# A change to a kernel

A Trainium2 kernel in Tile for eight cores. Each change is traced through the code before it is run; then its result is given, and at the end why.

## The inputs

From the reference program:

~~~python
D_MODEL = 1024
BATCH = 1
SEQ = 512
DEPTH = 1
CHUNK = 64
HEAD_DIM = 64
N_BRANCH = 4
BRANCH_WIDTH = D_MODEL // N_BRANCH
CONV_WIDTH = 3
SC_WIDTH = BRANCH_WIDTH
SB_HEADS = BRANCH_WIDTH // HEAD_DIM
SB_WIDTH = SB_HEADS * HEAD_DIM
SB_BLOCK = 128
RW_HEADS = BRANCH_WIDTH // HEAD_DIM
RW_WIDTH = RW_HEADS * HEAD_DIM
RW_DECAY_LORA = 64
RW_A_LORA = 64
RW_GATE_LORA = 128
RW_GN_EPS = 64e-5
RW_DECAY_SCALE = math.exp(-0.5)
SG_GROUPS = 4
SG_WIDTH = BRANCH_WIDTH
SG_GROUP_WIDTH = SG_WIDTH // SG_GROUPS
SG_CHUNK = 128
D_FF = ((8 * D_MODEL // 3 + 127) // 128) * 128
RMS_EPS = 1e-6
LN_EPS = 1e-5
SC_OFF = 0
SB_OFF = SC_OFF + 3 * SC_WIDTH
RW_OFF = SB_OFF + 3 * SB_WIDTH
RW_COLS = 3 * RW_WIDTH + RW_DECAY_LORA + RW_A_LORA + RW_GATE_LORA
SG_OFF = RW_OFF + RW_COLS
GATE_OFF = SG_OFF + 2 * SG_WIDTH
IN_COLS = GATE_OFF + N_BRANCH * D_MODEL
kernel_name = "hybrid_gated_parallel_streaming_encoder"
~~~

## The kernel

This version passes the check below. Parts that the changes do not touch are left out, as marked.

~~~python
from concourse import mybir
import concourse.bass as bass
import numpy as np
import ml_dtypes
AF = mybir.ActivationFunctionType
ALU = mybir.AluOpType
BF = mybir.dt.bfloat16
F32 = mybir.dt.float32
I32 = mybir.dt.int32
G8 = [list(range(8))]
def input_shard_spec():
    hd = ("core_a", "core_b")
    return {
        "rw_w0": (None, hd), "rw_a0": (None, hd), "rw_k_k": (None, hd), "rw_k_a": (None, hd),
        "rw_gn_g": (None, hd), "rw_gn_b": (None, hd), "rw_r_k": (None, hd, None),
        "sc_conv_w": (None, None, hd), "rw_w2": (None, None, hd), "rw_a2": (None, None, hd),
        "rw_g2": (None, None, hd), "sc_out": (None, None, hd), "sb_out": (None, None, hd),
        "rw_out": (None, None, hd), "sg_out": (None, None, hd),
    }
def _consts():
    p = np.arange(128)[:, None]
    a = p % 64
# ... lines 23 to 60 left out
def kernel(tc, ins, outs):
# ... lines 62 to 69 left out
    V, A, P, T, SP = nc.vector, nc.scalar, nc.gpsimd, nc.tensor, nc.sync
# ... lines 71 to 75 left out
    with tc.sbuf_pool(name="sb", bufs=1) as pool:
        MAIN = ("w_o", "w_u", "w_d", "evA", "evB", "evD", "evK", "evV", "evS", "evM", "mt", "gfn", "gfin", "xr",
                "pf", "wsc", "wsg", "wsb", "wrw", "hT", "cb", "cf", "cI", "nhalf", "dmy")
        XS = ("xt0", "xt1", "xh", "jk", "xn0", "xn1", "xnh")
        YS = ("aT", "ath", "akp", "acr", "aat", "gth", "mg0", "mg1", "mg2", "mg3", "mga1", "mga3")
# ... lines 81 to 86 left out
        def tl(shape, dt, name, tag=None, bufs=1):
            if not late[0] and any(name.startswith(m) for m in MAIN):
                p_ = pool
            elif name in XS:
                p_ = poolX
            elif name in YS:
                p_ = poolY[0]
            else:
                p_ = cur[0]
            if tag is None:
                return p_.tile(shape, dt, name=name)
            return p_.tile(shape, dt, name=name, tag=tag, bufs=bufs)
        xt = [tl([128, 1024], BF, f"xt{i}") for i in range(2)]
        xh = tl([2, 1024], BF, "xh")
        p128 = tl([10, 128], BF, "p128")
        p64 = tl([7, 64], BF, "p64")
        p64b = tl([6, 64], BF, "p64b")
        pgb = tl([4, 256], BF, "pgb")
        flg = tl([128, 1], F32, "flg")
        cI = tl([128, 128], BF, "cI")
        cb = tl([128, cb_np.shape[1] - 128], BF, "cb")
        cf = tl([128, 448], F32, "cf")
        nhalf = tl([128, 4], F32, "nhalf")
        V.memset(nhalf[:], -0.5)
        dmy0 = tl([128, 1], F32, "dmy0")
        A.activation(dmy0[:], nhalf[:, 0:1], AF.Tanh)
        A.dma_start(out=p128[2:10, :], in_=ins["mix_norm_g"][0].rearrange("(r c) -> r c", c=128))
        A.dma_start(out=cI[:], in_=cb_t[:, 0:128])
        A.dma_start(out=p128[0:2, :], in_=ins["rw_mu"][0, 768:1024].rearrange("(r c) -> r c", c=128))
        for n_, r_ in (("rw_w0", 3), ("rw_a0", 4), ("rw_k_k", 5), ("rw_k_a", 6)):
            P.dma_start(out=p64[r_:r_ + 1, :], in_=ins[n_][:, :])
        for i in range(2):
            SP.dma_start(out=xt[i][:], in_=ins["x"][0, bass.ds(s * 256 + i * 128, 128), :])
        SP.dma_start(out=xh[:], in_=ins["x"][0, bass.ds(s * 254, 2), :])
        SP.dma_start(out=p64[0:3, :], in_=ins["rw_mu"][0, 0:768].rearrange("(g c) -> g c", g=3)[:, bass.ds(h * 64, 64)])
        def C(k):
            o, n = off[k]
            return cI[:] if k == "ident" else cb[:, o - 128:o - 128 + n]
# ... lines 125 to 131 left out
        def ld64(dst, base, g):
            SP.dma_start(out=dst[:, :, g, :], in_=wv[:, :, bass.ds(base + g * 256 + h * 64, 64)])
# ... lines 134 to 155 left out
        w_g = tl([128, 8, 4, 256], BF, "w_g")
        def ld_g(b_):
            SP.dma_start(out=w_g[:, :, b_, :], in_=wv[:, :, bass.ds(3072 + b_ * 1024 + h * 256, 256)])
        ld_g(0)
        mneg = tl([128, 1024], BF, "mneg")
# ... lines 161 to 194 left out
        for hf in range(2):
# ... lines 196 to 198 left out
        def bulk_load(out_, in_):
            d = SP.dma_start(out=out_, in_=in_)
            if len(bulk) >= 3:
                tc.add_manual_dep(d.ins, bulk[-3].ins.name,
                                  mybir.DependencyInfo(mybir.DependencyClass.Sync, mybir.DependencyReason.DATA), reason="pace")
            bulk.append(d)
        w_o = tl([128, 8, 1024], BF, "w_o")
# ... lines 206 to 215 left out
        def load_wd(m_):
            w_ = 128 if m_ < 2 else 96
            t_ = tl([w_, 8, 1024], BF, f"w_d{m_}")
            for q_ in range(8):
                bulk_load(t_[:, q_, :], wdv[m_ * 128:m_ * 128 + w_, q_, :])
            w_d.append(t_)
# ... lines 222 to 230 left out
        evM = tl([128, 8, 128], BF, "evM")
        mt = tl([128, 8, 2, 64], BF, "mt")
        P.memset(mt[:], 0.0)
        psctx = tc.psum_pool(name="ps", bufs=1)
        pp = psctx.__enter__()
        def pst(shape, dt, tag, bufs):
            return pp.tile(shape, dt, tag=tag, bufs=bufs, name=tag)
        ET = mybir.EngineType
# ... lines 239 to 248 left out
        def small_params():
            V.tensor_scalar(out=om128[:], in0=q128[:, 0:2], scalar1=-1.0, scalar2=1.0, op0=ALU.mult, op1=ALU.add)
            V.tensor_scalar(out=om64[:], in0=q64[:, 0:3], scalar1=-1.0, scalar2=1.0, op0=ALU.mult, op1=ALU.add)
            V.tensor_scalar(out=hwa[:], in0=q64[:, 3:5], scalar1=0.5, scalar2=None, op0=ALU.mult)
            V.tensor_scalar(out=hka[:, 0:1], in0=q64[:, 6:7], scalar1=0.5, scalar2=None, op0=ALU.mult)
            V.tensor_scalar(out=hka[:, 1:2], in0=q64[:, 6:7], scalar1=-0.5, scalar2=1.0, op0=ALU.mult, op1=ALU.add)
        hgb = tl([128, 8], F32, "hgb")
        def late_params():
            prb = pst([128, 6], BF, "tp", 1)
            T.transpose(prb[0:64, :], p64b[:], ident[0:6, 0:6])
            T.transpose(prb[64:128, :], p64b[:], ident[0:6, 0:6])
            V.tensor_copy(q64[:, 7:13], prb[:])
            pgt = pst([128, 2, 4], BF, "tp", 1)
            for j_ in range(2):
                T.transpose(pgt[:, j_, :], pgb[:, j_ * 128:j_ * 128 + 128], ident[0:4, 0:4])
            V.tensor_scalar(out=hgb[:].rearrange("p (b j) -> p j b", j=2), in0=pgt[:], scalar1=0.5, scalar2=None, op0=ALU.mult)
        def rsq_pool(dst, src, add, n):
            np_ = src.shape[0]
            t_ = cur[0].tile([128, 4], F32, name="rt", tag="rt", bufs=2)
            P.tensor_scalar(out=t_[0:np_, 0:n], in0=src, scalar1=1.0, scalar2=float(add), op0=ALU.mult, op1=ALU.add)
            P.tensor_tensor(out=dst, in0=t_[0:np_, 0:n], in1=nhalf[0:np_, 0:n], op=ALU.pow)
# ... lines 270 to 273 left out
        def junk():
            return tl([128, 1024], BF, "jk", "jk", 2)
        V.scalar_tensor_tensor(out=junk()[:], in0=xt[0][:], scalar=1.0, in1=xt[0][:], op0=ALU.mult, op1=ALU.mult, accum_out=ss[0][:])
        A.activation(junk()[:], xt[1][:], AF.Square, accum_out=ss[1][:])
        A.activation(junk()[0:2, :], xh[:], AF.Square, accum_out=ss[2][0:2, :])
        pwm = pst([128, 512], F32, "pj", 2)
        def warm(n, w, src):
            for _ in range(n):
                T.matmul(pwm[:, 0:src.shape[-1]], lhsT=w, rhs=src, start=True, stop=True)
        warm(4, xt[0][:, 0:128], xt[0][:, 0:512])
        T.transpose(pr[:, 0:10], p128[:], ident[0:10, 0:10])
        T.transpose(pr[0:64, 10:17], p64[:], ident[0:7, 0:7])
        T.transpose(pr[64:128, 10:17], p64[:], ident[0:7, 0:7])
        warm(6, xt[1][:, 0:128], xt[1][:, 0:512])
        xn = [tl([128, 1024], BF, f"xn{i}") for i in range(2)]
        xnh = tl([2, 1024], BF, "xnh")
        for i in range(2):
            rsq_pool(rs[i][:], ss[i][:], EPS1, 1)
        rsq_pool(rs[2][0:2, :], ss[2][0:2, :], EPS1, 1)
        P.tensor_scalar(out=rs[2][0:2, :], in0=rs[2][0:2, :], scalar1=flg[0:2, :], scalar2=None, op0=ALU.mult)
        V.tensor_scalar(out=xn[0][:], in0=xt[0][:], scalar1=rs[0][:], scalar2=None, op0=ALU.mult)
        V.tensor_scalar(out=g32[:], in0=pr[:, 2:10], scalar1=32.0, scalar2=None, op0=ALU.mult)
        V.tensor_copy(q128[:, 0:2], pr[:, 0:2])
        V.tensor_copy(q64[:, 0:7], pr[:, 10:17])
        V.tensor_scalar(out=xn[1][:], in0=xt[1][:], scalar1=rs[1][:], scalar2=None, op0=ALU.mult)
        ph = pst([128, 8, 2], BF, "tp", 1)
        pts = []
        for i in range(2):
            pt = pst([128, 8, 128], BF, "rw", 2)
            for k in range(8):
                T.transpose(pt[:, k, :], xn[i][:, k * 128:k * 128 + 128], ident)
            pts.append(pt)
        for i in range(2):
            pt = pts[i]
            c0 = 2 + 128 * i
            for k in range(3):
                A.activation(hT[:, k, c0:c0 + 128], pt[:, k, :], AF.Copy, scale=g32[:, k:k + 1])
            V.tensor_tensor(out=hT[:, 3:8, c0:c0 + 128], in0=pt[:, 3:8, :],
                            in1=g32[:, 3:8].unsqueeze(2).to_broadcast([128, 5, 128]), op=ALU.mult)
# ... lines 313 to 316 left out
        V.tensor_tensor(out=hT[:, :, 0:2], in0=ph[:], in1=g32[:].unsqueeze(2).to_broadcast([128, 8, 2]), op=ALU.mult)
# ... lines 318 to 321 left out
        def proj128(w, col, c0, n, tag, bufs):
            ps = pst([128, n], F32, tag, bufs)
            for k in range(8):
                T.matmul(ps[:], lhsT=w[:, k, col:col + 128], rhs=hT[:, k, c0:c0 + n], start=(k == 0), stop=(k == 7))
            return ps
        def projPC(w, g, c0, n, tag, bufs):
            ps = pst([128, n], F32, tag, bufs)
            for k in range(8):
                for j in range(2):
                    T.matmul(ps[64 * j:64 * j + 64, :], lhsT=w[:, k, g, :], rhs=hT[:, k, c0 + 128 * j:c0 + 128 * j + n],
                             start=(k == 0), stop=(k == 7))
            return ps
# ... lines 334 to 336 left out
        def lerp_a(ps, n, om, name):
            t1 = tl([128, n], F32, name + "t", "lt%d" % n, 2)
            A.activation(t1[:], ps[:, 1:n + 1], AF.Copy, scale=om)
            return t1
        def lerp_b(ps, t1, n, mu, dt, name):
            z = tl([128, n], dt, name)
            V.scalar_tensor_tensor(out=z[:], in0=ps[:, 0:n], scalar=mu, in1=t1[:], op0=ALU.mult, op1=ALU.add)
            return z
        def v2(t):
            return t[:].rearrange("p (a b) -> p a b", a=2)
        def q4(fn):
            for i in range(2):
                for j in range(2):
                    fn(i, slice(64 * j, 64 * j + 64))
        def bc2(ap, n=64):
            return ap.unsqueeze(1).to_broadcast([128, 2, n])
        st_ = {}
        def proj_half(ps, w, g, c0, n, hf):
            for k in range(4 * hf, 4 * hf + 4):
                for j in range(2):
                    T.matmul(ps[64 * j:64 * j + 64, :], lhsT=w[:, k, g, :], rhs=hT[:, k, c0 + 128 * j:c0 + 128 * j + n],
                             start=(k == 0), stop=(k == 7))
        def mm8(ps, lf, rf, hf):
            for k in range(4 * hf, 4 * hf + 4):
                T.matmul(ps[:], lhsT=lf(k), rhs=rf(k), start=(k == 0), stop=(k == 7))
        def branch_a():
            ps_c = pst([128, 130], F32, "pj", 2)
            proj_half(ps_c, w_a, 1, 0, 130, 0)
            yield
            proj_half(ps_c, w_a, 1, 0, 130, 1)
            yield
            cs = tl([128, 130], F32, "cs")
            A.copy(cs[:], ps_c[:])
            ps_x = pst([128, 130], F32, "pj", 2)
            proj_half(ps_x, w_a, 2, 0, 130, 0)
            yield
            proj_half(ps_x, w_a, 2, 0, 130, 1)
            yield
            cx = tl([128, 130], F32, "cx")
            V.tensor_tensor(out=cx[:], in0=ps_x[:], in1=cs[:], op=ALU.mult)
            ps_b = pst([128, 130], F32, "tp", 1)
            proj_half(ps_b, w_a, 0, 0, 130, 0)
            yield
            proj_half(ps_b, w_a, 0, 0, 130, 1)
            ca = tl([128, 128], F32, "ca")
            P.tensor_scalar(out=ca[:], in0=cx[:, 2:130], scalar1=q64[:, 12:13], scalar2=None, op0=ALU.mult)
            yield
            cb2 = tl([128, 128], F32, "cb2")
            V.scalar_tensor_tensor(out=cb2[:], in0=cx[:, 1:129], scalar=q64[:, 11:12], in1=ca[:], op0=ALU.mult, op1=ALU.add)
            yield
            cc3 = tl([128, 128], F32, "cc3")
            V.scalar_tensor_tensor(out=cc3[:], in0=cx[:, 0:128], scalar=q64[:, 10:11], in1=cb2[:], op0=ALU.mult, op1=ALU.add)
            yield
            ya_ = tl([64, 256], BF, "ya_")
            for j in range(2):
                J = slice(64 * j, 64 * j + 64)
                V.tensor_tensor(out=ya_[:, 128 * j:128 * j + 128], in0=ps_b[J, 2:130], in1=cc3[J, :], op=ALU.mult)
            yield
            cc.remote_dma_broadcast_einops(evA[:], ya_[:], remote_sem=semA, repeat="R p f -> S p R f")
            cc.wait_inc(semA, 16, acquire=[evA[:]])
            yield
        def branch_d():
            GC = float(np.sqrt(2 / np.pi))
            hd = tl([128, 8, 128], BF, "hd")
            P.tensor_copy(hd[:], hT[:, :, bass.ds(2 + hh * 128, 128)])
            yield
            ps_sv = pst([128, 256], F32, "pj", 2)
            for hf in range(2):
                mm8(ps_sv, lambda k: hd[:, k, :], lambda k: w_sv[:, k, :], hf)
# ... lines 406 to 415 left out
            yield
            ps_su = pst([128, 128], F32, "pj", 2)
            for hf in range(2):
                mm8(ps_su, lambda k: w_su[:, k, :], lambda k: hd[:, k, :], hf)
# ... lines 420 to 427 left out
            tv = tl([128, 256], F32, "gvt")
            A.activation(tv[:], av[:], AF.Tanh, scale=GC)
            P.tensor_scalar(out=au[:], in0=au[:], scalar1=0.044715, scalar2=1.0, op0=ALU.mult, op1=ALU.add)
            P.tensor_tensor(out=au[:], in0=au[:], in1=zu[:], op=ALU.mult)
# ... lines 432 to 434 left out
            tu = tl([128, 128], F32, "gut")
            A.activation(tu[:], au[:], AF.Tanh, scale=GC)
            yield
            bs_ = tl([128, 6], F32, "bs_")
# ... lines 439 to 446 left out
            yield
            vn = tl([128, 128], F32, "vn")
            V.tensor_scalar(out=vn[:], in0=gv[:, bass.ds(gp * 128, 128)], scalar1=ba_[:, 0:1], scalar2=rv[:], op0=ALU.subtract, op1=ALU.mult)
            yield
            vn2 = tl([128, 128], F32, "vn2")
            P.tensor_tensor(out=vn2[:], in0=vn[:], in1=sgg[:], op=ALU.mult)
            vl = tl([128, 128], BF, "vl")
            P.tensor_tensor(out=vl[:], in0=vn2[:], in1=sgb[:], op=ALU.add)
            yield
            pmx = pst([128, 128], F32, "at", 1)
            for g_ in range(2):
                T.matmul(pmx[64 * g_:64 * g_ + 64, :], lhsT=vl[:, 64 * g_:64 * g_ + 64], rhs=wT[:, g_, :], start=True, stop=True)
            yield
            mx = tl([128, 128], F32, "mx")
            V.tensor_tensor(out=mx[:], in0=pmx[:], in1=sbs[:], op=ALU.add)
            yd = tl([128, 128], BF, "yd")
            V.scalar_tensor_tensor(out=yd[:], in0=mx[:], scalar=0.5, in1=gu[:], op0=ALU.mult, op1=ALU.mult)
            yield
            cc.remote_dma_broadcast_einops(evD[:], yd[:], remote_sem=semD, repeat="R p f -> S p R f")
            cc.wait_inc(semD, 16, acquire=[evD[:]])
            yield
        def branch_g():
            ps_g = pst([128, 257], F32, "pj", 2)
            for hf in range(2):
                mm8(ps_g, lambda k: w_wag[:, k, 128:256], lambda k: hT[:, k, 1:258], hf)
                yield
            zgt = lerp_a(ps_g, 256, om128[:, 1:2], "zg")
            yield
            zg = lerp_b(ps_g, zgt, 256, q128[:, 1:2], F32, "zg")
            rkr = tl([128, 128], BF, "rkr")
            V.scalar_tensor_tensor(out=rkr[:], in0=st_["zr"][:], scalar=q64[:, 7:8], in1=st_["km"][:], op0=ALU.mult, op1=ALU.mult)
            yield
            tg = tl([128, 256], F32, "tg")
            A.activation(tg[:], zg[:], AF.Tanh, scale=0.5)
            yield
            sg = tl([128, 256], BF, "sg")
            P.tensor_scalar(out=sg[:], in0=tg[:], scalar1=0.5, scalar2=0.5, op0=ALU.mult, op1=ALU.add)
            yield
            pgb = pst([128, 2, 128], F32, "pj", 2)
            for j in range(2):
                T.matmul(pgb[64 * j:64 * j + 64, 0, :], lhsT=wg2[:], rhs=sg[:, 128 * j:128 * j + 128], start=True, stop=True)
            T.matmul(pgb[:, 1, :], lhsT=C("bones"), rhs=rkr[:], start=True, stop=True)
            yield
            gs = tl([128, 128], F32, "gs")
            A.copy(gs[:], pgb[:, 0, :])
            bo = tl([128, 128], F32, "bo")
            V.tensor_tensor(out=bo[:], in0=pgb[:, 1, :], in1=st_["zv"][:], op=ALU.mult)
            bob = tl([128, 128], F32, "bob")
            P.tensor_scalar(out=bob[:], in0=bo[:], scalar1=q64[:, 9:10], scalar2=None, op0=ALU.add)
            st_["gs"], st_["bob"] = gs, bob
            yield
        def branch_t():
            vsel = tl([128, 4, 64], BF, "vsel")
            aT = tl([128, 4, 256], BF, "aT")
            th, cR, at = {}, {}, {}
            def scores(qb):
                psc = pst([128, 512], F32, "at", 1)
                T.matmul(psc[:], lhsT=ident, rhs=mneg[:, qb * 512:qb * 512 + 512], start=True, stop=False)
                T.matmul(psc[:], lhsT=st_["qT"][:, 128 * qb:128 * qb + 128], rhs=evK[:, bass.ds(2 * h, 2), :], start=False, stop=True)
                return psc
            def keep(qb, psc):
                th[qb] = tl([128, 512], F32, "ath", "ath", 2)
                A.activation(th[qb][:], psc[:], AF.Tanh, scale=0.5)
            def kp(qb):
                P.tensor_scalar(out=th[qb][:], in0=th[qb][:], scalar1=-0.5, scalar2=0.5, op0=ALU.mult, op1=ALU.add)
                cR[qb] = tl([128, 513], F32, "acr", "acr", 2)
                P.memset(cR[qb][:, 512:513], 1.0)
            def scan(qb, hf):
                o = 256 - 256 * hf
                V.tensor_tensor_scan(out=cR[qb][:, o:o + 256][:, ::-1], data0=th[qb][:, o:o + 256][:, ::-1], data1=th[qb][:, o:o + 256][:, ::-1],
                                     initial=(1.0 if hf == 0 else cR[qb][:, 256:257]), op0=ALU.mult, op1=ALU.bypass)
            def diff(qb):
                at[qb] = tl([128, 512], BF, "aat", "aat", 2)
                for hf in range(2):
                    P.tensor_tensor(out=at[qb][:, hf * 256:hf * 256 + 256], in0=cR[qb][:, 1 + hf * 256:257 + hf * 256], in1=cR[qb][:, hf * 256:hf * 256 + 256], op=ALU.subtract)
            def trn(qb):
                pat = pst([128, 4, 128], BF, "tp", 1)
                for kb in range(4):
                    T.transpose(pat[:, kb, :], at[qb][:, kb * 128:kb * 128 + 128], ident)
                return pat
            p0 = scores(0)
# ... lines 528 to 555 left out
            yield
            pyb = pst([64, 256], F32, "at", 1)
            for kb in range(4):
                T.matmul(pyb[:], lhsT=vsel[:, kb, :], rhs=aT[:, kb, :], start=(kb == 0), stop=(kb == 3))
            yield
            yb = tl([64, 256], BF, "yb")
            A.copy(yb[:], pyb[:])
            yield
            cc.remote_dma_broadcast_einops(evB[:], yb[:], remote_sem=semB, repeat="R p f -> S p R f")
            cc.wait_inc(semB, 16, acquire=[evB[:]])
            yield
        gth = tl([128, 4, 2, 256], BF, "gth")
        def branch_G():
            prev = None
            for b_ in (0, 3, 1, 2):
                for dt in range(2):
                    pg = pst([128, 256], F32, "pj", 2)
                    for hf in range(2):
                        mm8(pg, lambda k: w_g[:, k, b_, dt * 128:dt * 128 + 128], lambda k: hT[:, k, 2:258], hf)
                        if hf == 0 and prev is not None:
                            prev()
                        if hf == 0:
                            yield
                    def prev(pg=pg, b_=b_, dt=dt):
                        A.activation(gth[:, b_, dt, :], pg[:], AF.Tanh, scale=0.5, bias=hgb[:, 2 * b_ + dt:2 * b_ + dt + 1])
                    yield
            prev()
            yield
        def zmm(b_, nm, ev, tags):
            pz_ = []
            evr = ev[:].rearrange("p (h s) f -> p h s f", s=2)
            for dt in range(2):
                pzz = pst([128, 256], F32, *tags)
                if nm == "sg_out":
                    for c_ in range(2):
                        for g_ in range(2):
                            T.matmul(pzz[:, 128 * c_:128 * c_ + 128], lhsT=wo_[nm][:, g_, dt * 128:dt * 128 + 128],
                                     rhs=evr[:, 2 * g_ + c_, bass.ds(s, 1), :], start=(g_ == 0), stop=(g_ == 1))
                else:
                    for g_ in range(4):
                        T.matmul(pzz[:], lhsT=wo_[nm][:, g_, dt * 128:dt * 128 + 128],
                                 rhs=evr[:, g_, bass.ds(s, 1), :], start=(g_ == 0), stop=(g_ == 3))
                pz_.append(pzz)
            return pz_
        def zmul(b_, pz_):
            t_ = tl([128, 2, 256], F32, f"mg{b_}", "ath", 2)
            for dt in range(2):
                V.scalar_tensor_tensor(out=t_[:, dt, :], in0=gth[:, b_, dt, :], scalar=1.0, in1=pz_[dt][:], op0=ALU.add, op1=ALU.mult)
            return t_
        def zadd(b_, x_, y_):
            n_ = tl([128, 2, 256], F32, f"mga{b_}", "acr", 2)
            for dt in range(2):
                P.tensor_tensor(out=n_[:, dt, :], in0=x_[:, dt, :], in1=y_[:, dt, :], op=ALU.add)
            return n_
        gens = {"a": branch_a(), "d": branch_d(), "g": branch_g(), "t": branch_t(), "G": branch_G()}
        def fill(spec):
            for c_ in spec:
                if c_ != " ":
                    next(gens[c_])
        ps_wa = proj128(w_wag, 0, 1, 257, "pj", 2)
        t1wa = lerp_a(ps_wa, 256, om128[:, 0:1], "zwa")
        zwa = lerp_b(ps_wa, t1wa, 256, q128[:, 0:1], BF, "zwa")
        fill("d")
        ps_k = projPC(w_r, 1, 1, 129, "pj", 2)
        tw = tl([64, 256], BF, "tw")
        A.activation(tw[:], zwa[0:64, :], AF.Tanh)
        t1k = lerp_a(ps_k, 128, om64[:, 1:2], "zk")
        zk = lerp_b(ps_k, t1k, 128, q64[:, 1:2], F32, "zk")
        ps_r = projPC(w_r, 0, 1, 129, "pj", 2)
        ps_v = projPC(w_r, 2, 1, 129, "tp", 1)
        pslw = pst([128, 128], F32, "rw", 2)
# ... lines 627 to 631 left out
        kq = tl([128, 128], BF, "kq")
        A.activation(kq[:], zk[:], AF.Square, scale=q64[:, 5:6])
        kx = tl([128, 128], F32, "kx")
        V.tensor_scalar(out=kx[:], in0=zk[:], scalar1=q64[:, 5:6], scalar2=None, op0=ALU.mult)
        thw = tl([128, 128], F32, "thw")
        tha = tl([128, 128], F32, "tha")
        A.activation(thw[:], pslw[:], AF.Tanh, scale=0.5, bias=hwa[:, 0:1])
        pss = pst([128, 2], F32, "rw2", 1)
        T.matmul(pss[:], lhsT=kq[:], rhs=C("bones")[:, 0:65:64], start=True, stop=True)
        A.activation(tha[:], psla[:], AF.Tanh, scale=0.5, bias=hwa[:, 1:2])
        ps_qk = pst([128, 256], F32, "at", 1)
        for k in range(8):
            T.matmul(ps_qk[:], lhsT=w_q[:, k, 0:2, :], rhs=hT[:, k, 2:258], start=(k == 0), stop=(k == 7))
        CW = 0.5 * float(np.exp(-0.5))
        xs = tl([128, 2], F32, "xs")
        V.tensor_scalar(out=xs[:], in0=pss[:], scalar1=1e-24, scalar2=None, op0=ALU.max)
# ... lines 648 to 650 left out
        V.tensor_scalar(out=lw[:], in0=thw[:], scalar1=-CW, scalar2=-CW, op0=ALU.mult, op1=ALU.add)
        L = tl([128, 2, 64], F32, "L")
        V.tensor_tensor_scan(out=L[:].rearrange("p a b -> p (a b)"), data0=rst, data1=lw[:], initial=0.0, op0=ALU.mult, op1=ALU.add)
# ... lines 654 to 656 left out
        V.tensor_scalar(out=nag[:], in0=tha[:], scalar1=-0.5, scalar2=-0.5, op0=ALU.mult, op1=ALU.add)
        kms = tl([128, 128], F32, "kms")
        A.activation(kms[:], tha[:], AF.Identity, scale=hka[:, 0:1], bias=hka[:, 1:2])
        km = tl([128, 128], F32, "km")
        P.tensor_tensor(out=km[:], in0=zk[:], in1=kms[:], op=ALU.mult)
# ... lines 662 to 672 left out
        V.tensor_tensor(out=kn[:], in0=kx[:], in1=pkn[:], op=ALU.mult)
        ar = tl([128, 2, 2, 64], BF, "ar")
        V.tensor_tensor(out=ar[:, :, 0, :], in0=v2(kn), in1=E1[:, :, 0:64], op=ALU.mult)
        bn = tl([128, 128], F32, "bn")
        V.tensor_tensor(out=bn[:], in0=kn[:], in1=nag[:], op=ALU.mult)
        bt = tl([128, 2, 64], BF, "bt")
        V.tensor_tensor(out=bt[:], in0=v2(bn), in1=En[:], op=ALU.mult)
        V.tensor_tensor(out=ar[:, :, 1, :], in0=v2(zr), in1=E1[:, :, 1:65], op=ALU.mult)
# ... lines 681 to 689 left out
        for b_ in range(2):
# ... lines 691 to 694 left out
        q4(lambda i, J: T.matmul(pX[J, i, :], lhsT=ar[J, i, 0, :], rhs=bt[J, i, :], start=True, stop=True))
        pA = pst([128, 2, 4, 64], F32, "rwA", 1)
        q4(lambda i, J: T.matmul(pA[J, i, 0:2, :], lhsT=bt[J, i, :], rhs=ar[J, i, :, :], start=True, stop=True))
        q4(lambda i, J: T.matmul(pA[J, i, 2:4, :], lhsT=kt[J, i, :], rhs=ar[J, i, :, :], start=True, stop=True))
        PT = tl([128, 2, 2, 64], BF, "PT0")
# ... lines 700 to 710 left out
        RX = tl([128, 2, 3, 64], BF, "RX")
        fill("a a")
        AM = tl([128, 2, 3, 64], BF, "AM")
        V.tensor_tensor(out=PT[:, :, 0, :], in0=pA[:, :, 0, :], in1=bc2(C("xt16")), op=ALU.mult)
        V.tensor_tensor(out=Pn[:], in0=pX[:], in1=bc2(C("x16")), op=ALU.mult)
        zv = lerp_b(ps_v, t1v, 128, q64[:, 2:3], BF, "zv")
        st_["zv"] = zv
        V.tensor_tensor(out=RX[:, :, 2, :], in0=pX[:], in1=bc2(C("xof")), op=ALU.mult)
        V.tensor_tensor(out=AM[:, 0, :, :], in0=pA[:, 0, 1:4, :],
                        in1=C("m4")[:, 64:256].rearrange("p (a b) -> p a b", a=3), op=ALU.mult)
# ... lines 721 to 729 left out
        for st in range(4):
            last = st == 3
            pa = pst([128, 2, 2, 64], F32, "rw", 2)
            if not last:
                q4(lambda i, J: T.matmul(pa[J, i, :, :], lhsT=Pn[J, i, :], rhs=PT[J, i, :, :], start=True, stop=True))
                pb = pst([128, 2, 64], F32, "rw2", 1)
                q4(lambda i, J: T.matmul(pb[J, i, :], lhsT=PT[J, i, 0, :], rhs=Pn[J, i, :], start=True, stop=True))
            else:
                q4(lambda i, J: T.matmul(pa[J, i, 1, :], lhsT=Pn[J, i, :], rhs=PT[J, i, 1, :], start=True, stop=True))
            PT2 = tl([128, 2, 2, 64], BF, f"PT{st + 1}", "PTt_", 2)
            if not last:
                Pn2 = tl([128, 2, 64], BF, f"Pn{st + 1}", "Pnt_", 2)
                A.copy(Pn2[:], pb[:])
                V.tensor_copy(PT2[:, :, 0, :], pa[:, :, 0, :])
            V.tensor_tensor(out=PT2[:, :, 1, :], in0=pa[:, :, 1, :], in1=PT[:, :, 1, :], op=ALU.add)
            PT, Pn = PT2, Pn2
            if st == 0:
                V.tensor_tensor(out=AM[:, 1, :, :], in0=pA[:, 1, 1:4, :],
                                in1=C("m4")[:, 64:256].rearrange("p (a b) -> p a b", a=3), op=ALU.mult)
                late_params()
            elif st == 1:
                pT = pst([128, 2, 4, 64], F32, "rwA", 1)
                q4(lambda i, J: T.matmul(pT[J, i, 0, :], lhsT=ar[J, i, 0, :], rhs=i64[J, :], start=True, stop=True))
                q4(lambda i, J: T.matmul(pT[J, i, 1, :], lhsT=bh[J, i, :], rhs=i64[J, :], start=True, stop=True))
                q4(lambda i, J: T.matmul(pT[J, i, 2, :], lhsT=kh[J, i, :], rhs=i64[J, :], start=True, stop=True))
                q4(lambda i, J: T.matmul(pT[J, i, 3, :], lhsT=zv2[J, i, :], rhs=i64[J, :], start=True, stop=True))
                A.copy(tm[:, 0, :, :], pT[:, 0, 1:4, :])
                A.copy(tm[:, 1, :, :], pT[:, 1, 1:4, :])
                A.copy(RX[:, :, 0, :], pT[:, :, 0, :])
            elif st == 2:
                fill("a t")
            else:
                pAV = pst([128, 2, 64], F32, "rwA", 1)
                q4(lambda i, J: T.matmul(pAV[J, i, :], lhsT=AM[J, i, 1, :], rhs=tm[J, i, 2, :], start=True, stop=True))
                A.copy(RX[:, :, 1, :], pAV[:])
                fill("a t")
        pRN = [pst([128, 3, 64], F32, "rw", 2), pst([128, 3, 64], F32, "rw", 2)]
        pNT = pst([128, 2, 64], F32, "rw2", 1)
        q4(lambda i, J: T.matmul(pNT[J, i, :], lhsT=RX[J, i, 2, :], rhs=PT[J, i, 1, :], start=True, stop=True))
        q4(lambda i, J: T.matmul(pRN[i][J, :, :], lhsT=PT[J, i, 1, :], rhs=RX[J, i, :, :], start=True, stop=True))
        NT = tl([128, 2, 64], BF, "NT")
        V.tensor_copy(NT[:], pNT[:])
        RN = tl([128, 2, 3, 64], BF, "RN")
        A.copy(RN[:, 0, :, :], pRN[0][:])
        V.tensor_copy(RN[:, 1, :, :], pRN[1][:])
        fill("t a a t")
        pN2 = pst([128, 2, 64], F32, "rw2", 1)
        q4(lambda i, J: T.matmul(pN2[J, i, :], lhsT=RN[J, i, 2, :], rhs=NT[J, i, :], start=True, stop=True))
        pR1 = pst([128, 2, 2, 64], F32, "rw", 2)
        q4(lambda i, J: T.matmul(pR1[J, i, :, :], lhsT=NT[J, i, :], rhs=RN[J, i, 0:2, :], start=True, stop=True))
        N2 = tl([128, 2, 64], BF, "N2")
        A.copy(N2[:], pN2[:])
        R1 = tl([128, 2, 2, 64], BF, "R1")
        V.tensor_tensor(out=R1[:], in0=pR1[:], in1=RN[:, :, 0:2, :], op=ALU.add)
        fill("a G G t")
        pWU = pst([128, 2, 2, 64], F32, "rw", 2)
        q4(lambda i, J: T.matmul(pWU[J, i, :, :], lhsT=N2[J, i, :], rhs=R1[J, i, :, :], start=True, stop=True))
        WU = tl([128, 2, 2, 64], BF, "WU")
        V.tensor_tensor(out=WU[:], in0=pWU[:], in1=R1[:], op=ALU.add)
        fill("t a d d")
        pPF = pst([128, 2, 2, 64], F32, "rw", 2)
        q4(lambda i, J: T.matmul(pPF[J, i, 0, :], lhsT=WU[J, i, 0, :], rhs=tm[J, i, 0, :], start=True, stop=True))
        q4(lambda i, J: T.matmul(pPF[J, i, 1, :], lhsT=WU[J, i, 0, :], rhs=AM[J, i, 0, :], start=True, stop=True))
        PTt = tl([128, 2, 64], BF, "PTt")
        V.tensor_tensor(out=PTt[:], in0=pPF[:, :, 0, :], in1=dg[:], op=ALU.add)
        FT = tl([128, 2, 64], BF, "FT")
        V.tensor_tensor(out=FT[:], in0=pPF[:, :, 1, :], in1=ar[:, :, 1, :], op=ALU.add)
        fill("d d t")
        J0, J1 = slice(0, 64), slice(64, 128)
        Jc = (J0, J0, J1, J1)
        cji = ((0, 0), (0, 1), (1, 0), (1, 1))
        pQ = [pst([128, 128], F32, tg_, nb_) for tg_, nb_ in (("rw", 2), ("rw", 2), ("rw2", 1), ("rwA", 1))]
        SP_ = tl([128, 4, 128], BF, "SP_")
        def chainQ(c):
            j, i = cji[c]
            for Jo in ((Jc[c + 1],) if c < 3 else (J0, J1)):
                o = pQ[c][Jo, 0:64]
                T.matmul(o, lhsT=tm[Jc[c], i, 0, :], rhs=WU[Jc[c], i, 1, :], start=True, stop=False)
                T.matmul(o, lhsT=tm[Jc[c], i, 1, :], rhs=tm[Jc[c], i, 2, :], start=False, stop=(c == 0))
        def chainP(c):
            j, i = cji[c]
            for Jo in ((Jc[c + 1],) if c < 3 else (J0, J1)):
                if c > 0:
                    T.matmul(pQ[c][Jo, 0:64], lhsT=PTt[Jc[c], i, :], rhs=SP_[Jc[c], c, 0:64], start=False, stop=True)
                if c < 3:
                    T.matmul(pQ[c][Jo, 64:128], lhsT=PTt[Jc[c], i, :],
                             rhs=(i64[J0, :] if c == 0 else SP_[Jc[c], c, 64:128]), start=True, stop=True)
            if c < 3:
                V.tensor_copy(SP_[Jc[c + 1], c + 1, :], pQ[c][Jc[c + 1], :])
        for c in range(4):
            chainQ(c)
        chainP(0)
        fill("g t d")
        chainP(1)
        fill("g d")
        chainP(2)
        fill("G t d g")
        chainP(3)
        sE = tl([128, 64], BF, "sE")
        V.tensor_copy(sE[:], pQ[3][:, 0:64])
        cc.remote_dma_broadcast_einops(evS[:], sE[:], remote_sem=semS, repeat="R p f -> S p R f")
        cc.wait_inc(semS, 16, acquire=[evS[:]])
        pH = pst([128, 2, 64], F32, "rw", 2)
        HT = tl([128, 4, 64], BF, "HT")
# ... lines 834 to 837 left out
        V.tensor_copy(HT[J1, 2:4, :], pH[J1, :, :])
        pY = [pst([128, 64], F32, "rwA", 1), pst([128, 64], F32, "rw2", 1)]
        for c in range(4):
            j, i = cji[c]
            J = Jc[c]
            T.matmul(pY[i][J, :], lhsT=AM[J, i, 0, :], rhs=WU[J, i, 1, :], start=True, stop=False)
            T.matmul(pY[i][J, :], lhsT=AM[J, i, 2, :], rhs=tm[J, i, 2, :], start=False, stop=False)
            if c > 0:
                T.matmul(pY[i][J, :], lhsT=FT[J, i, :], rhs=SP_[J, c, 0:64], start=False, stop=False)
        fill("g G t d")
        fill("G g G d")
        fill("G t g t d")
        Sin = tl([128, 64], BF, "Sin")
        V.tensor_scalar(out=Sin[:], in0=evS[:, bass.ds(2 * h, 1), :].rearrange("p a b -> p (a b)"), scalar1=flg[:], scalar2=None, op0=ALU.mult)
        for c in range(4):
            j, i = cji[c]
            T.matmul(pY[i][Jc[c], :], lhsT=(FT[Jc[c], i, :] if c == 0 else HT[Jc[c], c, :]), rhs=Sin[Jc[c], :], start=False, stop=True)
        bs2 = tl([128, 2, 6], F32, "bs2")
        ba2 = tl([128, 2, 2], F32, "ba2")
        for i in range(2):
            V.bn_stats(out=bs2[:, i, :], in_=pY[i][:])
        for i in range(2):
            V.bn_aggr(out=ba2[:, i, :], in_=bs2[:, i, :])
        rg = tl([128, 2], F32, "rg")
        rsq_pool(rg[:], ba2[:, :, 1], 64e-5, 2)
        fill("G d t G d g")
        yn = tl([128, 2, 64], BF, "yn")
        for i in range(2):
            V.tensor_scalar(out=yn[:, i, :], in0=pY[i][:], scalar1=ba2[:, i, 0:1], scalar2=rg[:, i:i + 1], op0=ALU.subtract, op1=ALU.mult)
        fill("G d t t G g")
        pyt = pst([128, 2, 64], F32, "rw2", 1)
        q4(lambda i, J: T.matmul(pyt[J, i, :], lhsT=yn[J, i, :], rhs=i64[J, :], start=True, stop=True))
        y1 = tl([128, 128], F32, "y1")
        V.scalar_tensor_tensor(out=y1[:], in0=pyt[:].rearrange("p a b -> p (a b)"), scalar=q64[:, 8:9], in1=st_["bob"][:], op0=ALU.mult, op1=ALU.add)
        yc = tl([64, 256], BF, "yc")
        for j in range(2):
            J = slice(64 * j, 64 * j + 64)
            V.tensor_tensor(out=yc[:, 128 * j:128 * j + 128], in0=y1[J, :], in1=st_["gs"][J, :], op=ALU.mult)
        cc.remote_dma_broadcast_einops(evC[:], yc[:], remote_sem=semC, repeat="R p f -> S p R f")
        cc.wait_inc(semC, 16, acquire=[evC[:]])
        fill("G t d")
        pz0 = zmm(0, "sc_out", evA, ("rw", 2))
        z0 = zmul(0, pz0)
        pz3 = zmm(3, "sg_out", evD, ("rw", 2))
        z3 = zmul(3, pz3)
        acc = zadd(3, z0, z3)
        fill("G G G")
        pz1 = zmm(1, "sb_out", evB, ("rw", 2))
        z1 = zmul(1, pz1)
        acc = zadd(1, acc, z1)
        fill("G G")
        pz_ = zmm(2, "rw_out", evC, ("rw", 2))
        t_ = tl([128, 2, 256], F32, "mg2", "ath", 2)
        for dt in range(2):
            V.scalar_tensor_tensor(out=t_[:, dt, :], in0=gth[:, 2, dt, :], scalar=1.0, in1=pz_[dt][:], op0=ALU.add, op1=ALU.mult)
            V.tensor_tensor(out=mt[:, bass.ds(4 * s, 4), dt, :], in0=acc[:, dt, :].rearrange("p (q t) -> p q t", q=4),
                            in1=t_[:, dt, :].rearrange("p (q t) -> p q t", q=4), op=ALU.add)
        msctx.__exit__(None, None, None)
        cctx.__exit__(None, None, None)
        with tc.collective(replica_groups=G8, shared_outs=[evM[:]], sems=1) as c2:
            (sm,) = c2.sems
            c2.remote_dma_broadcast_einops(evM[:], mt[:].rearrange("p a b c -> p a (b c)"), remote_sem=sm, rearrange="R p S f -> S p R f")
            c2.wait_inc(sm, 16, acquire=[evM[:]])
        ms = tl([128, 4, 128], BF, "ms")
        V.tensor_copy(ms[:], evM[:].rearrange("p (h s) f -> p h s f", s=2)[:, :, bass.ds(sq, 1), :].rearrange("p h o f -> p h (o f)"))
        psctx.__exit__(None, None, None)
        psctx = tc.psum_pool(name="ps2", bufs=1)
        pp2 = psctx.__enter__()
        pu = [pp2.tile([128 if m % 3 < 2 else 96, 512], F32, name=f"pu{m}") for m in range(6)]
        pX1 = pp2.tile([128, 512], F32, name="pX1")
        for kc in range(8):
            for hf in range(2):
                T.matmul(pX1[64 * hf:64 * hf + 64, :], lhsT=ms[:, kc // 2, (kc % 2) * 64:(kc % 2) * 64 + 64],
                         rhs=w_o[:, kc, hf * 512:hf * 512 + 512], start=(kc == 0), stop=(kc == 7))
        yctx.__exit__(None, None, None)
        p1ctx.__exit__(None, None, None)
# ... lines 914 to 920 left out
        pfp = pp2.tile([128, 36], BF, name="pfp", tag="pmisc")
# ... lines 922 to 930 left out
        V.tensor_scalar(out=gf[:], in0=pfp[:, 24:32], scalar1=32.0, scalar2=None, op0=ALU.mult)
        gl = tl([128, 512], F32, "gl")
        P.tensor_scalar(out=gl[:], in0=gfin[:], scalar1=32.0, scalar2=None, op0=ALU.mult)
        def rowscale(ssq, nm):
            pm = pp2.tile([128, 1], F32, name="pm", tag="pmisc")
            T.matmul(pm[:], lhsT=pairm, rhs=ssq[:], start=True, stop=True)
            r0 = tl([128, 1], F32, nm + "r0")
            V.tensor_copy(r0[:], pm[:])
            r_ = tl([128, 1], F32, nm + "r")
            rsq_pool(r_[:], r0[:], EPS1, 1)
            return r_
        def warm2(n, w, src):
            pw2 = pp2.tile([128, 512], F32, name="pw2", tag="pmisc")
            for _ in range(n):
                T.matmul(pw2[:, 0:src.shape[-1]], lhsT=w, rhs=src, start=True, stop=True)
        x1 = tl([128, 512], F32, "x1")
        x1b = tl([128, 512], BF, "x1b")
        jn = tl([128, 512], F32, "jn")
        sn = tl([128, 1], F32, "sn")
        V.scalar_tensor_tensor(out=x1[:], in0=pX1[:], scalar=0.5, in1=xr[:], op0=ALU.mult, op1=ALU.add)
        V.scalar_tensor_tensor(out=jn[:], in0=x1[:], scalar=1.0, in1=x1[:], op0=ALU.mult, op1=ALU.mult, accum_out=sn[:])
        A.copy(x1b[:], x1[:])
        dmy = tl([128, 1], F32, "dmy_")
        A.activation(dmy[:], x1b[:, 0:1], AF.Silu)
        rn = rowscale(sn, "n2")
        h2 = tl([128, 512], BF, "h2")
        V.tensor_scalar(out=h2[:], in0=x1b[:], scalar1=rn[:], scalar2=None, op0=ALU.mult)
        ph2 = pp2.tile([128, 4, 128], BF, name="ph2", tag="pmisc")
        for j in range(4):
            T.transpose(ph2[:, j, :], h2[:, j * 128:j * 128 + 128], ident)
        h2m = [tl([128, 128], BF, f"h2m{j}") for j in range(4)]
        gfv = gf[:].rearrange("p (f j) -> p j f", f=2)
        for j in range(4):
            if j % 2 == 0:
                V.tensor_tensor(out=h2m[j][:].rearrange("p (f t) -> p f t", f=2), in0=ph2[:, j, :].rearrange("p (f t) -> p f t", f=2),
                                in1=gfv[:, j, :].unsqueeze(2).to_broadcast([128, 2, 64]), op=ALU.mult)
            else:
                for hf in range(2):
                    A.activation(h2m[j][:, hf * 64:hf * 64 + 64], ph2[:, j, hf * 64:hf * 64 + 64], AF.Copy, scale=gf[:, hf * 4 + j:hf * 4 + j + 1])
        with tc.collective(replica_groups=G8, shared_outs=[e[:] for e in evH], sems=4) as c3:
            for j in range(4):
                c3.remote_dma_broadcast_einops(evH[j][:], h2m[j][:], remote_sem=c3.sems[j], repeat="R p f -> S p R f")
            for j in range(4):
                c3.wait_inc(c3.sems[j], 16, acquire=[evH[j][:]])
        def upmm(m, k_):
            j, hf = k_ // 2, k_ % 2
            w_ = 128 if m % 3 < 2 else 96
            c0 = (m % 3) * 128
            T.matmul(pu[m][:], lhsT=w_u[:, hf * 4 + j, m // 3, c0:c0 + w_],
                     rhs=evH[j][:, :, hf * 64:hf * 64 + 64], start=(k_ == 0), stop=(k_ == 7))
        acts = []
        for q in range(3):
            w_ = 128 if q < 2 else 96
            for k_ in range(8):
# ... lines 985 to 987 left out
            for m in (q, q + 3):
                u_ = tl([w_, 512], F32, f"up{m}")
                A.activation(u_[:], pu[m][:], AF.Copy, scale=fc[0:w_, 4 * m + 2:4 * m + 3])
                V.scalar_tensor_tensor(out=u_[:, 1:512], in0=pu[m][:, 0:511], scalar=fc[0:w_, 4 * m + 1:4 * m + 2], in1=u_[:, 1:512], op0=ALU.mult, op1=ALU.add)
                V.scalar_tensor_tensor(out=u_[:, 2:512], in0=pu[m][:, 0:510], scalar=fc[0:w_, 4 * m:4 * m + 1], in1=u_[:, 2:512], op0=ALU.mult, op1=ALU.add)
                us.append(u_)
            sl = tl([w_, 512], F32, f"sl{q}")
            A.activation(sl[:], us[0][:], AF.Silu)
            a_ = tl([w_, 512], BF, f"act{q}")
            (P if q < 2 else V).tensor_tensor(out=a_[:], in0=sl[:], in1=us[1][:], op=ALU.mult)
            acts.append(a_)
        with tc.collective(replica_groups=G8, shared_outs=[e[:] for e in evF], sems=3) as c4:
            for m in range(3):
# ... lines 1001 to 1003 left out
        pD = pp2.tile([128, 512], F32, name="pD", tag="pX1")
# ... lines 1005 to 1011 left out
        V.tensor_tensor(out=x2[:], in0=pD[:], in1=x1[:], op=ALU.add)
# ... lines 1013 to 1015 left out
        V.tensor_tensor(out=xg[:], in0=x2[:], in1=gl[:], op=ALU.mult)
        rf = rowscale(sf, "n3")
        ob = tl([128, 512], BF, "ob")
        V.tensor_scalar(out=ob[:, 0:320], in0=xg[:, 0:320], scalar1=rf[:], scalar2=None, op0=ALU.mult)
        A.activation(ob[:, 320:512], xg[:, 320:512], AF.Copy, scale=rf[:])
        with tc.collective(replica_groups=G8, shared_outs=[evO[:]], sems=1) as c5:
            (sm,) = c5.sems
# ... lines 1023 to 1025 left out
        for hf in range(2):
# ... lines 1027 to 1030 left out
~~~

## The check

Each version is built for the chip and then run in the instruction-level simulator with its race detector on. The run must end, and the outputs must be finite and agree with the reference within bounds. A version can fail by a data race, a semaphore race, a deadlock, NaN or inf, wrong values, a read of memory that it has not written, or a refusal by the build. The simulator fills memory that was never written with NaN and refuses most reads of bytes that still belong to an earlier tile. Tile gives a tile its slot at its first write; tiles of one tag take their slots in the order in which the code first writes them, while other ready work may be reordered; a deadlock over slots is found when the kernel is built.

## Change 1, to the kernel above

~~~diff
--- before.py
+++ after.py
@@ -108,6 +108,8 @@
         cf = tl([128, 448], F32, "cf")
         nhalf = tl([128, 4], F32, "nhalf")
         V.memset(nhalf[:], -0.5)
+        zz = tl([128, 512], BF, "dmyz")
+        V.memset(zz[:], 0.0)
         dmy0 = tl([128, 1], F32, "dmy0")
         A.activation(dmy0[:], nhalf[:, 0:1], AF.Tanh)
         A.dma_start(out=p128[2:10, :], in_=ins["mix_norm_g"][0].rearrange("(r c) -> r c", c=128))
@@ -280,11 +282,11 @@
         def warm(n, w, src):
             for _ in range(n):
                 T.matmul(pwm[:, 0:src.shape[-1]], lhsT=w, rhs=src, start=True, stop=True)
-        warm(4, xt[0][:, 0:128], xt[0][:, 0:512])
+        warm(13, zz[:, 0:128], zz[:])
         T.transpose(pr[:, 0:10], p128[:], ident[0:10, 0:10])
         T.transpose(pr[0:64, 10:17], p64[:], ident[0:7, 0:7])
         T.transpose(pr[64:128, 10:17], p64[:], ident[0:7, 0:7])
-        warm(6, xt[1][:, 0:128], xt[1][:, 0:512])
+        warm(5, xt[1][:, 0:128], xt[1][:, 0:512])
         xn = [tl([128, 1024], BF, f"xn{i}") for i in range(2)]
         xnh = tl([2, 1024], BF, "xnh")
         for i in range(2):
@@ -453,7 +455,7 @@
             vl = tl([128, 128], BF, "vl")
             P.tensor_tensor(out=vl[:], in0=vn2[:], in1=sgb[:], op=ALU.add)
             yield
-            pmx = pst([128, 128], F32, "at", 1)
+            pmx = pst([128, 128], F32, "rw2", 1)
             for g_ in range(2):
                 T.matmul(pmx[64 * g_:64 * g_ + 64, :], lhsT=vl[:, 64 * g_:64 * g_ + 64], rhs=wT[:, g_, :], start=True, stop=True)
             yield
@@ -565,22 +567,21 @@
             cc.wait_inc(semB, 16, acquire=[evB[:]])
             yield
         gth = tl([128, 4, 2, 256], BF, "gth")
+        done_G = []
         def branch_G():
-            prev = None
             for b_ in (0, 3, 1, 2):
                 for dt in range(2):
                     pg = pst([128, 256], F32, "pj", 2)
                     for hf in range(2):
                         mm8(pg, lambda k: w_g[:, k, b_, dt * 128:dt * 128 + 128], lambda k: hT[:, k, 2:258], hf)
-                        if hf == 0 and prev is not None:
-                            prev()
-                        if hf == 0:
-                            yield
-                    def prev(pg=pg, b_=b_, dt=dt):
-                        A.activation(gth[:, b_, dt, :], pg[:], AF.Tanh, scale=0.5, bias=hgb[:, 2 * b_ + dt:2 * b_ + dt + 1])
-                    yield
-            prev()
-            yield
+                        if hf == 1:
+                            done_G.append((pg, b_, dt))
+                        yield
+        def branch_E():
+            while True:
+                pg, b_, dt = done_G.pop(0)
+                A.activation(gth[:, b_, dt, :], pg[:], AF.Tanh, scale=0.5, bias=hgb[:, 2 * b_ + dt:2 * b_ + dt + 1])
+                yield
         def zmm(b_, nm, ev, tags):
             pz_ = []
             evr = ev[:].rearrange("p (h s) f -> p h s f", s=2)
@@ -607,7 +608,7 @@
             for dt in range(2):
                 P.tensor_tensor(out=n_[:, dt, :], in0=x_[:, dt, :], in1=y_[:, dt, :], op=ALU.add)
             return n_
-        gens = {"a": branch_a(), "d": branch_d(), "g": branch_g(), "t": branch_t(), "G": branch_G()}
+        gens = {"a": branch_a(), "d": branch_d(), "g": branch_g(), "t": branch_t(), "G": branch_G(), "E": branch_E()}
         def fill(spec):
             for c_ in spec:
                 if c_ != " ":
@@ -746,6 +747,7 @@
             if st == 0:
                 V.tensor_tensor(out=AM[:, 1, :, :], in0=pA[:, 1, 1:4, :],
                                 in1=C("m4")[:, 64:256].rearrange("p (a b) -> p a b", a=3), op=ALU.mult)
+                fill("a a")
                 late_params()
             elif st == 1:
                 pT = pst([128, 2, 4, 64], F32, "rwA", 1)
@@ -756,13 +758,14 @@
                 A.copy(tm[:, 0, :, :], pT[:, 0, 1:4, :])
                 A.copy(tm[:, 1, :, :], pT[:, 1, 1:4, :])
                 A.copy(RX[:, :, 0, :], pT[:, :, 0, :])
+                fill("G")
             elif st == 2:
-                fill("a t")
+                fill("t G")
             else:
                 pAV = pst([128, 2, 64], F32, "rwA", 1)
                 q4(lambda i, J: T.matmul(pAV[J, i, :], lhsT=AM[J, i, 1, :], rhs=tm[J, i, 2, :], start=True, stop=True))
                 A.copy(RX[:, :, 1, :], pAV[:])
-                fill("a t")
+                fill("t E G a")
         pRN = [pst([128, 3, 64], F32, "rw", 2), pst([128, 3, 64], F32, "rw", 2)]
         pNT = pst([128, 2, 64], F32, "rw2", 1)
         q4(lambda i, J: T.matmul(pNT[J, i, :], lhsT=RX[J, i, 2, :], rhs=PT[J, i, 1, :], start=True, stop=True))
@@ -772,7 +775,7 @@
         RN = tl([128, 2, 3, 64], BF, "RN")
         A.copy(RN[:, 0, :, :], pRN[0][:])
         V.tensor_copy(RN[:, 1, :, :], pRN[1][:])
-        fill("t a a t")
+        fill("a G t t")
         pN2 = pst([128, 2, 64], F32, "rw2", 1)
         q4(lambda i, J: T.matmul(pN2[J, i, :], lhsT=RN[J, i, 2, :], rhs=NT[J, i, :], start=True, stop=True))
         pR1 = pst([128, 2, 2, 64], F32, "rw", 2)
@@ -781,12 +784,12 @@
         A.copy(N2[:], pN2[:])
         R1 = tl([128, 2, 2, 64], BF, "R1")
         V.tensor_tensor(out=R1[:], in0=pR1[:], in1=RN[:, :, 0:2, :], op=ALU.add)
-        fill("a G G t")
+        fill("a E G G t")
         pWU = pst([128, 2, 2, 64], F32, "rw", 2)
         q4(lambda i, J: T.matmul(pWU[J, i, :, :], lhsT=N2[J, i, :], rhs=R1[J, i, :, :], start=True, stop=True))
         WU = tl([128, 2, 2, 64], BF, "WU")
         V.tensor_tensor(out=WU[:], in0=pWU[:], in1=R1[:], op=ALU.add)
-        fill("t a d d")
+        fill("E t a d d")
         pPF = pst([128, 2, 2, 64], F32, "rw", 2)
         q4(lambda i, J: T.matmul(pPF[J, i, 0, :], lhsT=WU[J, i, 0, :], rhs=tm[J, i, 0, :], start=True, stop=True))
         q4(lambda i, J: T.matmul(pPF[J, i, 1, :], lhsT=WU[J, i, 0, :], rhs=AM[J, i, 0, :], start=True, stop=True))
@@ -819,9 +822,9 @@
         for c in range(4):
             chainQ(c)
         chainP(0)
-        fill("g t d")
+        fill("d g g t")
         chainP(1)
-        fill("g d")
+        fill("G d")
         chainP(2)
         fill("G t d g")
         chainP(3)
@@ -844,9 +847,7 @@
             T.matmul(pY[i][J, :], lhsT=AM[J, i, 2, :], rhs=tm[J, i, 2, :], start=False, stop=False)
             if c > 0:
                 T.matmul(pY[i][J, :], lhsT=FT[J, i, :], rhs=SP_[J, c, 0:64], start=False, stop=False)
-        fill("g G t d")
-        fill("G g G d")
-        fill("G t g t d")
+        fill("g E G d g G d t t d g")
         Sin = tl([128, 64], BF, "Sin")
         V.tensor_scalar(out=Sin[:], in0=evS[:, bass.ds(2 * h, 1), :].rearrange("p a b -> p (a b)"), scalar1=flg[:], scalar2=None, op0=ALU.mult)
         for c in range(4):
@@ -860,13 +861,14 @@
             V.bn_aggr(out=ba2[:, i, :], in_=bs2[:, i, :])
         rg = tl([128, 2], F32, "rg")
         rsq_pool(rg[:], ba2[:, :, 1], 64e-5, 2)
-        fill("G d t G d g")
+        fill("t g E G")
         yn = tl([128, 2, 64], BF, "yn")
         for i in range(2):
             V.tensor_scalar(out=yn[:, i, :], in0=pY[i][:], scalar1=ba2[:, i, 0:1], scalar2=rg[:, i:i + 1], op0=ALU.subtract, op1=ALU.mult)
-        fill("G d t t G g")
-        pyt = pst([128, 2, 64], F32, "rw2", 1)
+        fill("t G g d")
+        pyt = pst([128, 2, 64], F32, "rwA", 1)
         q4(lambda i, J: T.matmul(pyt[J, i, :], lhsT=yn[J, i, :], rhs=i64[J, :], start=True, stop=True))
+        fill("t E")
         y1 = tl([128, 128], F32, "y1")
         V.scalar_tensor_tensor(out=y1[:], in0=pyt[:].rearrange("p a b -> p (a b)"), scalar=q64[:, 8:9], in1=st_["bob"][:], op0=ALU.mult, op1=ALU.add)
         yc = tl([64, 256], BF, "yc")
@@ -875,17 +877,16 @@
             V.tensor_tensor(out=yc[:, 128 * j:128 * j + 128], in0=y1[J, :], in1=st_["gs"][J, :], op=ALU.mult)
         cc.remote_dma_broadcast_einops(evC[:], yc[:], remote_sem=semC, repeat="R p f -> S p R f")
         cc.wait_inc(semC, 16, acquire=[evC[:]])
-        fill("G t d")
+        fill("t t d G d d G")
         pz0 = zmm(0, "sc_out", evA, ("rw", 2))
         z0 = zmul(0, pz0)
         pz3 = zmm(3, "sg_out", evD, ("rw", 2))
         z3 = zmul(3, pz3)
         acc = zadd(3, z0, z3)
-        fill("G G G")
+        fill("E G G E")
         pz1 = zmm(1, "sb_out", evB, ("rw", 2))
         z1 = zmul(1, pz1)
         acc = zadd(1, acc, z1)
-        fill("G G")
         pz_ = zmm(2, "rw_out", evC, ("rw", 2))
         t_ = tl([128, 2, 256], F32, "mg2", "ath", 2)
         for dt in range(2):
@@ -898,6 +899,9 @@
             (sm,) = c2.sems
             c2.remote_dma_broadcast_einops(evM[:], mt[:].rearrange("p a b c -> p a (b c)"), remote_sem=sm, rearrange="R p S f -> S p R f")
             c2.wait_inc(sm, 16, acquire=[evM[:]])
+        wmp = pst([128, 512], F32, "pj", 2)
+        for _ in range(7):
+            T.matmul(wmp[:], lhsT=mt[:, 0, :, :].rearrange("p b c -> p (b c)"), rhs=w_o[:, 0, 0:512], start=True, stop=True)
         ms = tl([128, 4, 128], BF, "ms")
         V.tensor_copy(ms[:], evM[:].rearrange("p (h s) f -> p h s f", s=2)[:, :, bass.ds(sq, 1), :].rearrange("p h o f -> p h (o f)"))
         psctx.__exit__(None, None, None)
@@ -943,6 +947,8 @@
             pw2 = pp2.tile([128, 512], F32, name="pw2", tag="pmisc")
             for _ in range(n):
                 T.matmul(pw2[:, 0:src.shape[-1]], lhsT=w, rhs=src, start=True, stop=True)
+        for _ in range(11):
+            T.matmul(pu[4][:], lhsT=ms[:, 0, :], rhs=w_o[:, 0, 0:512], start=True, stop=True)
         x1 = tl([128, 512], F32, "x1")
         x1b = tl([128, 512], BF, "x1b")
         jn = tl([128, 512], F32, "jn")
@@ -972,6 +978,8 @@
                 c3.remote_dma_broadcast_einops(evH[j][:], h2m[j][:], remote_sem=c3.sems[j], repeat="R p f -> S p R f")
             for j in range(4):
                 c3.wait_inc(c3.sems[j], 16, acquire=[evH[j][:]])
+        for _ in range(6):
+            T.matmul(pu[4][:], lhsT=h2m[0][:], rhs=w_o[:, 0, 0:512], start=True, stop=True)
         def upmm(m, k_):
             j, hf = k_ // 2, k_ % 2
             w_ = 128 if m % 3 < 2 else 96
~~~

### Trace

1. The hunks in order, without judgement.
   - New `zz` (tile `dmyz`, [128,512] BF, SBUF) is zeroed on VectorE.
   - `warm(4, xt[0]…)` becomes `warm(13, zz[:, 0:128], zz[:])`, and the second warm goes from 6 to 5 calls. Both write `pwm` (tag `pj`).
   - `pmx` moves from tag `at` to `rw2`.
   - `branch_G` loses its `prev` closure. A list `done_G` and a new generator `branch_E` run the Tanh into `gth`.
   - `fill("a a")` is put before `late_params()` at `st == 0`. All later fill strings are re-dealt.
   - `pyt` moves from `rw2` to `rwA`.
   - `wmp` (tag `pj`) gets seven matmuls from `mt` and `w_o`. `pu[4]` gets eleven from `ms`, then six from `h2m[0]`.

2. `zz`: the name `dmyz` starts with `dmy`, so `tl` takes it from the main pool. The writer is `V.memset(zz[:], 0.0)`, printed before any reader. The matmul takes lhsT [128,128] and rhs [128,512] into `pwm` [128,512] F32, exactly one 2 KiB bank. Growth is 1 KiB per partition. Every call has `start=True`, and zeros are finite. Legal and written.

3. G against E: does `done_G.pop(0)` ever meet an empty list? `branch_G` appends on every second step.
   - G1 at `st` 1; G2 at `st` 2 (entry 1); `"t E G a"` pops entry 1, then G3.
   - `"a G t t"` G4 (entry 2); `"a E G G t"` pops entry 2, then G5 and G6 (entry 3); `"E t a d d"` pops entry 3.
   - `"G d"` G7; `"G t d g"` G8 (entry 4); the long fill pops entry 4, then G9 and G10 (entry 5).
   - `"t g E G"` pops entry 5, then G11; `"t G g d"` G12 (entry 6); `"t E"` pops entry 6.
   - G13 and G14 (entry 7); `"E G G E"` pops entry 7, does G15 and G16 (entry 8), pops entry 8.
   
   Sixteen G and eight E, with no pop on an empty list. All of `gth` is written before its `zmul`: blocks 0 and 3 need entries 1 to 4, block 1 entries 5 and 6, block 2 entries 7 and 8.

4. The other totals, old against new over the printed fills after the `st` loop starts: g 8 and 8, d 14 and 14, t 16 and 16, a 6 and 6 (new: 2+1+1+1+1). With the printed `fill("a a")` before the loop, a is 8 in both versions. No generator is over-run by the re-dealing.

5. Where does `branch_a` stand when the new `fill("a a")` runs? Its segments, one per `next`:
   - 1, 2: `ps_c`. 3, 4: `cs` and `ps_x`.
   - 5: `cx` and the first half of `ps_b = pst([128, 130], F32, "tp", 1)`.
   - 6: the second half of `ps_b`, then `ca`. 7: `cb2`. 8: `cc3`.
   - 9: `ya_`, which reads `ps_b`. 10: the `evA` broadcast and wait.
   
   The broadcast must happen for `zmm(0, "sc_out", evA, …)`, and an eleventh `next` would raise StopIteration. So ten steps are taken in the passing kernel. Eight are printed, so two lie on left-out lines.

6. Are those two before or after the `st` loop? After the loop's start and before the `evA` use, the only left-out lines are the four between `HT = tl(...)` and `V.tensor_copy(HT[J1, 2:4, :], pH[J1, :, :])`. The `pH` products and the copy for `HT[J0, 1]` must be there, since `HT[Jc[c], c, :]` is read for c = 1. Those four lines are not shown, but that work fills them. All other left-out stretches after `fill` is defined precede the loop. Two earlier steps is therefore the strongly favoured reading, and the generator stands at 4 when the loop begins.

7. The new `fill("a a")` then executes segments 5 and 6 before `late_params()`. Segment 6 issues `P.tensor_scalar(out=ca[:], in0=cx[:, 2:130], scalar1=q64[:, 12:13], …)`. Who writes `q64[:, 12:13]`? The earlier printed copy is `V.tensor_copy(q64[:, 0:7], pr[:, 10:17])`, columns 0 to 6. Columns 7 to 12 come from `V.tensor_copy(q64[:, 7:13], prb[:])` inside `late_params`, now later in the code. So `ca` reads a column not yet written, and the copy is ordered behind that read.

8. The PSUM tag is hit as well. `ps_b` takes the single `tp` slot in segment 5. `late_params` then asks `prb = pst([128, 6], BF, "tp", 1)`, and tiles of one tag are first written in code order. So `T.transpose(prb[0:64, :], …)` must follow the release of `ps_b`.
   - `ps_b` is released only after its last reader, `V.tensor_tensor(out=ya_…, in0=ps_b[J, 2:130], in1=cc3[J, :])`, in segment 9.
   - `cc3` needs `cb2`, and `cb2` reads `q64[:, 11:12]` in segment 7. That is issued from `"t E G a"` at `st == 3`, after `late_params`.
   - `q64[:, 11:12]` is written by the copy from `prb`.
   
   Chain: `prb` slot → `ps_b` release → `ya_` → `cc3` → `cb2` → `q64` copy → `prb`. This is a closed ring that no reordering of ready work opens. In the old version segments 5 and 6 ran at `st` 2 and 3, after `late_params`, so both `tp` tiles there had already been released.

9. Remaining places. `pyt` in `rwA` follows `pY[0]`, whose last readers, the `yn` operations, are printed before it. `pmx` in `rw2` falls among other one-slot users; its position in `branch_d` is partly left out. `wmp` reads `mt` as [128,128], and `mt` is memset and then filled. `pu[4]` is [128,512], since 4 % 3 = 1, and its later `upmm` starts with `start=(k_ == 0)`. The Trainium skill's PSUM page says `first_mm` clears the bits over the bank and overwrites, so the warm-up values vanish there.

10. Weighing: two faults come from one moved fill. The unwritten scalar column would be read for `ca` at run time. The `tp` ring is found earlier, when slots are assigned at build, and holds on every schedule. The remaining doubt is the place of the two unseen `a` steps. The forecast is a deadlock over the `tp` slot, with the unwritten read behind it.

Verdict before the run: it deadlocks (chance of passing: 8 in 100).

### Result

The version deadlocked.

~~~text
concourse.bass_interp.DeadlockException: Deadlock detected!
Tile tp_640 (needed by I-641, InstMatmult from kernel.py::260) is waiting for a slot of tag 'tp' (without tag= or offset=, a tile's tag is its name) of pool 'ps' (bufs=1); all of that tag's slots are held by tp_621.
If the tiles on a line above must be live at the same time, raise bufs= for their tag or give some of them another tag.
Core 0, ins I-642, InstMatmult from kernel.py::261 deadlocked waiting for instruction I-641, InstMatmult from kernel.py::260 to start in instruction I-642
Core 0, ins I-643, InstTensorCopy from kernel.py::262 deadlocked waiting for instruction I-641, InstMatmult from kernel.py::260 to complete in instruction I-643
Core 0, ins I-643, InstTensorCopy from kernel.py::262 deadlocked waiting for instruction I-642, InstMatmult from kernel.py::261 to complete in instruction I-643
Core 0, ins I-645, InstMatmult from kernel.py::265 deadlocked waiting for instruction I-641, InstMatmult from kernel.py::260 to start in instruction I-645
Core 0, ins I-645, InstMatmult from kernel.py::265 deadlocked waiting for instruction I-642, InstMatmult from kernel.py::261 to start in instruction I-645
Core 0, ins I-646, InstMatmult from kernel.py::265 deadlocked waiting for instruction I-641, InstMatmult from kernel.py::260 to start in instruction I-646
Core 0, ins I-646, InstMatmult from kernel.py::265 deadlocked waiting for instruction I-645, InstMatmult from kernel.py::265 to start in instruction I-646
Core 0, ins I-647, InstTensorScalarPtr from kernel.py::266 deadlocked waiting for instruction I-645, InstMatmult from kernel.py::265 to complete in instruction I-647
Core 0, ins I-647, InstTensorScalarPtr from kernel.py::266 deadlocked waiting for instruction I-646, InstMatmult from kernel.py::265 to complete in instruction I-647
Core 0, ins I-647, InstTensorScalarPtr from kernel.py::266 deadlocked waiting for instruction I-641, InstMatmult from /op
~~~

## Trying a fix

Step 8 found it: tp_640, needed by I-641, is `prb`; tp_621 is `ps_b`; I-643 is the waiting `q64` copy. The message is cut at its end. Putting `late_params()` before the added `fill("a a")` also mends step 7's early `q64[:, 12:13]` read.

~~~diff
--- before.py
+++ after.py
@@ -748,6 +748,6 @@
                 V.tensor_tensor(out=AM[:, 1, :, :], in0=pA[:, 1, 1:4, :],
                                 in1=C("m4")[:, 64:256].rearrange("p (a b) -> p a b", a=3), op=ALU.mult)
+                late_params()
                 fill("a a")
-                late_params()
             elif st == 1:
                 pT = pst([128, 2, 4, 64], F32, "rwA", 1)
~~~

Both `late_params` tiles are read out before `ps_b` asks for `tp`, and columns 7 to 12 of `q64` are written before `ca`, `cb2` and `cc3` read them. The first four printed `t` steps still fall between `ps_b` and `ya_`, as before the change. All step totals stay. The risk is a second fault over `pj`, where `pg`, `ps_g` and the `branch_d` tiles share two slots, or over `pmx` in `rw2`; both orders look open. Chance of passing: 85 in 100.

The patched version passed the check.

The run confirms that calling `late_params()` first ends the deadlock; the patched version was not run on a chip. The patch cures the fault and gives up only the order of two neighbouring calls. That `tp_621` is `ps_b` rests on the two `a` steps that the trace placed on left-out lines. The numbers in the message fit it, if tiles and instructions share one count, as the gap at 644 for `pgt` suggests: after 621 come the sixteen matmuls of `ps_b`, the tile `ca` and its one write, and then 640 for `prb`. No run tested the other hunks alone, so each is unproven by itself, and the code shows no second place to mend.

## Why change 1 failed

The deciding rule is the stated check rule that tiles of one tag are first written in code order, together with the code's data dependences and `bufs` of 1. In the kernel before the change, the `a` steps that take `ps_b` and write `ca` came at `st` 2 and 3, after `late_params()`, if the two unprinted steps lie before the loop. That order kept the slot free and the `q64` columns written.

On a chip. The build stops while the instructions are being ordered, so no program exists and nothing reaches a chip.

The trace in hindsight. The forecast was right. Step 8 decided it, building on step 7's reading of the `q64` columns.

Step 1 is false in "All later fill strings are re-dealt": `fill("d d t")` and `fill("G t d g")` are unchanged. The recounts in steps 3 and 4 hold: 16 G, 8 E, and 8 g, 14 d, 16 t, 6 a after the loop begins.

Steps 5 and 6 placed two `a` steps on left-out lines; the wait on a `tp` slot fits generator position 4 at the loop's start. Step 6 is false as worded in "All other left-out stretches after `fill` is defined precede the loop": lines 914 to 920 and others follow the loop, but only after the `evA` use, so its conclusion stands. Step 9 left `pmx` partly open; the patched version keeps it in `rw2`, and its pass closes that for the check.

The second fault, `ca` reading `q64[:, 12:13]` unwritten, was never reached by a run, since the build stopped first. The patched version does not have it, because `late_params()` comes first.

To carry over. When a generator step is moved earlier past a helper, check whether both request tiles of one tag, and whether the tiles that then hold all of that tag's slots can be released only after work that the helper itself does. List every column that the moved step reads, and where it is written.
